# A change to a kernel

A Trainium2 kernel in raw Bass. Each change is traced through the code before it is run; then its result is given, and at the end why.

## The inputs

From the reference program:

~~~python
D_MODEL = 1024
BATCH = 1
SEQ = 128
DEPTH = 1
DEC_BATCH = 1
DEC_SEQ = 512
PAST_LEN = 256
GRID_W = 64
D_CONV = 512
CONV_K = 31
D_MLSTM = 512
N_HEADS = 4
HEAD_DIM = D_MLSTM // N_HEADS
CHUNK = 64
N_GROUPS = 4
EXPERTS_PER_GROUP = 4
N_EXPERTS = N_GROUPS * EXPERTS_PER_GROUP
TOP_K_IN_GROUP = 2
D_EXPERT = 256
N_ADA = 6
EPS = 1e-6
N_IN = 2 * D_CONV + 4 * D_MLSTM + 4 * N_HEADS + 2 * D_MODEL
kernel_name = 'hybrid_conv_mlstm_hmoe_diffusion_step'
_drawn_inputs = setup_inputs
def setup_inputs(seed: int = 0) -> dict:
    key = jax.random.key(seed)
    ks = jax.random.split(key, 32)
    nrm = lambda k, shape, s: jax.random.normal(k, shape, jnp.float32) * s
    D = D_MODEL
    f_bias = jnp.linspace(3.0, 6.0, N_HEADS, dtype=jnp.float32)
    gate_sel = jnp.array([0.0, 1.0], jnp.float32)[None, None, :, None]
    b_gates = nrm(ks[12], (DEPTH, 2, 2, N_HEADS), 0.1) + gate_sel * f_bias
    return {
        'x_prompt': nrm(ks[0], (BATCH, SEQ, D), 1.0),
        'x_sample': nrm(ks[1], (DEC_BATCH, DEC_SEQ, D), 1.0),
        'state_C': nrm(ks[2], (DEC_BATCH, DEPTH, 2, N_HEADS, HEAD_DIM, HEAD_DIM), 0.3),
        'state_n': nrm(ks[3], (DEC_BATCH, DEPTH, 2, N_HEADS, HEAD_DIM), 0.3),
        'state_m': nrm(ks[4], (DEC_BATCH, DEPTH, 2, N_HEADS), 0.5),
        'c': nrm(ks[5], (DEC_BATCH, D), 1.0),
        'c_ctx': nrm(ks[6], (D,), 1.0),
        'norm1_g': 1.0 + nrm(ks[7], (DEPTH, D), 0.05),
        'w_ada': nrm(ks[8], (DEPTH, D, N_ADA * D), 0.5 * D ** -0.5),
        'b_ada': nrm(ks[9], (DEPTH, N_ADA * D), 0.02),
        'w_in': nrm(ks[10], (DEPTH, D, N_IN), D ** -0.5),
        'b_in': nrm(ks[11], (DEPTH, N_IN), 0.02),
        'b_gates': b_gates,
        'w_dw': nrm(ks[13], (DEPTH, CONV_K, D_CONV), CONV_K ** -0.5),
        'b_dw': nrm(ks[14], (DEPTH, D_CONV), 0.02),
        'conv_ln_g': 1.0 + nrm(ks[15], (DEPTH, D_CONV), 0.05),
        'conv_ln_b': nrm(ks[16], (DEPTH, D_CONV), 0.02),
        'w_conv_out': nrm(ks[17], (DEPTH, D_CONV, D), D_CONV ** -0.5),
        'mlstm_hn_g': 1.0 + nrm(ks[18], (DEPTH, D_MLSTM), 0.05),
        'w_mlstm_out': nrm(ks[19], (DEPTH, D_MLSTM, D), D_MLSTM ** -0.5),
        'w_o': nrm(ks[20], (DEPTH, D, D), D ** -0.5),
        'norm2_g': 1.0 + nrm(ks[21], (DEPTH, D), 0.05),
        'w_rg': nrm(ks[22], (DEPTH, D, N_GROUPS), D ** -0.5),
        'b_rg': nrm(ks[23], (DEPTH, N_GROUPS), 0.01),
        'w_re': nrm(ks[24], (DEPTH, D, N_EXPERTS), D ** -0.5),
        'b_re': nrm(ks[25], (DEPTH, N_EXPERTS), 0.01),
        'w_e_gate': nrm(ks[26], (DEPTH, N_EXPERTS, D, D_EXPERT), D ** -0.5),
        'w_e_up': nrm(ks[27], (DEPTH, N_EXPERTS, D, D_EXPERT), D ** -0.5),
        'w_e_down': nrm(ks[28], (DEPTH, N_EXPERTS, D_EXPERT, D), D_EXPERT ** -0.5),
        'norm_final_g': 1.0 + nrm(ks[29], (D,), 0.05),
    }
def setup_inputs(seed=0):
    import zlib
    import numpy as np
    out = dict(_drawn_inputs(seed))
    spreads = {}
    factors = {'state_C': 8.0,
     'state_n': 8.0,
     'state_m': 8.0,
     'b_dw': 8.0,
     'conv_ln_g': 6.649,
     'conv_ln_b': 7.014,
     'mlstm_hn_g': 8.0,
     'norm2_g': 2.88,
     'b_rg': 8.0,
     'b_re': 7.197}
    for name, (base, spread) in spreads.items():
        noise = np.random.default_rng([zlib.crc32(name.encode()), seed]).standard_normal(out[name].shape)
        drawn = base * np.exp(spread * noise) if base else spread * noise
        out[name] = __import__('jax').numpy.asarray(drawn.astype(out[name].dtype))
    for name, factor in factors.items():
        out[name] = (out[name] * factor).astype(out[name].dtype)
    return out
~~~

## The kernel

This version passes the check below. Parts that the changes do not touch are left out, as marked.

~~~python
from contextlib import ExitStack
import concourse.bass as bass
from concourse import mybir
P = 128
D = 1024
KT = D // P
TP, TL = 128, 512
T = TP + TL
NT = T // P
HALF = T // 2
H, HD = 4, 128
DI = H * HD
# ... lines 13 to 22 left out
NE, GE, NG = 16, 4, 4
DE = 256
CAP = P
# ... lines 26 to 28 left out
NB = NE + OVER
NS = NB + NB % 2
FILL = (NS - NE) // 2
# ... lines 32 to 42 left out
MUL, ADD, SUB, MAX, MIN = ALU.mult, ALU.add, ALU.subtract, ALU.max, ALU.min
# ... lines 44 to 103 left out
def build(nc, a, out):
# ... lines 105 to 113 left out
    y_d = nc.dram_tensor("y_d", [NS * CAP, D], F32, kind="Internal").ap()
    ident = keep("ident", [P, P])
# ... lines 116 to 128 left out
    rms = keep("rms", [P, 32])
# ... lines 130 to 194 left out
    x2 = place("x2", 0, [P, NT, D])
# ... lines 196 to 212 left out
    slot_i = place("slot_i", R0 + 3 * K + 128, [P, NS], I32)
    expert_i = place("expert_i", R0 + 4 * K + 640, [P, NS], I32)
# ... lines 215 to 218 left out
    ob = place("ob", 59 * K, [P, 2, NT, 2, NS], BF16)
    obh = place("obh", 62 * K, [P, 2, NT, NS])
    orow = place("orow", 64 * K, [P, NS - NE, NE])
# ... lines 222 to 237 left out
    bg2 = place("bg2", R0 + 5 * K, [P, 2, D])
    gfb = place("gfb", R0 + 13 * K, [P, D])
    ya = place("ya", 20 * K, [P, NT, D])
    yb = place("yb", 40 * K, [P, NT, D])
    yo = place("yo", 60 * K, [P, NT, D])
    fsq = place("fsq", 84 * K, [P, D])
# ... lines 244 to 246 left out
    psum = top.enter_context(nc.psum_tensor("psum", [P, 8, 512], F32))
    flat = psum[:, :, :].rearrange("p b n -> p (b n)")
# ... lines 249 to 311 left out
    y_act, y_dve = sem("y_act"), sem("y_dve")
    y_st = [sem(f"y_st{i}") for i in range(2)]
    yg_in = [sem(f"yg_in{i}") for i in range(NT)]
    f_scaled, f_both, f_gated, f_sum, f_ss, f_inv, f_rstd, f_out = (
        sem(n) for n in ("f_scaled", "f_both", "f_gated", "f_sum", "f_ss", "f_inv", "f_rstd", "f_out"))
# ... lines 317 to 337 left out
    def head_psum(h):
        at = (6, 4)[h % 2] * 512
        return flat[:, at:at + T]
# ... lines 341 to 359 left out
    def split_matmuls(pe, dst, pairs):
        n = 3 * len(pairs)
        k = 0
        for lh, ll, rh, rl in pairs:
# ... lines 364 to 380 left out
    def routing(dve, then):
# ... lines 382 to 415 left out
        then(dve.tensor_scalar(qc, pc, float(CAP), None, ALU.is_ge))
        for k in range(2, -(-T // CAP)):
            then(dve.scalar_tensor_tensor(out=qc, in0=pc, scalar=float(k * CAP), in1=qc, op0=ALU.is_ge, op1=ADD))
# ... lines 419 to 425 left out
        then(dve.scalar_tensor_tensor(out=place_in, in0=q, scalar=-float(CAP), in1=pos, op0=MUL, op1=ADD))
# ... lines 427 to 437 left out
        then(dve.tensor_tensor(obh[:, :, :, :].rearrange("p i t n -> p (i t) n"),
                               iota[:, 0:NS].unsqueeze(1).to_broadcast([P, 2 * NT, NS]), flat2(2, NS), ALU.is_equal))
        dve.tensor_scalar(ob[:, :, :, 0, :], obh[:, :, :, :], tokcol[:, :], None, MUL)
        for i in range(2):
            ins = dve.tensor_tensor(ob[:, i, :, 1, :], obh[:, i, :, :], over(iota[:, 0:NT], NS), MUL)
        ins.then_inc(hots, 1)
        dve.wait_ge(rt_pe, 2)
        then(dve.tensor_copy(r1[:, 16, 0:2 * NS], psum[:, 6, 0:2 * NS]))
        then(dve.scalar_tensor_tensor(out=r1[:, 17, 0:NS], in0=r1[:, 16, NS:2 * NS], scalar=float(P), in1=r1[:, 16, 0:NS],
                                      op0=MUL, op1=ADD))
        dve.tensor_copy(slot_i[:, :], r1[:, 17, 0:NS]).then_inc(slots, 1)
        then(dve.scalar_tensor_tensor(out=pair_of(6), in0=pair_of(2), scalar=float(CAP), in1=pair_of(4), op0=MUL, op1=ADD))
        dve.tensor_copy(row_i[:, :, :].rearrange("p t i -> p i t"), pair_of(6))
        dve.wait_ge(rt_exp, 2)
        then(dve.tensor_reduce(col(7), rexp[0], AX, ADD))
        then(dve.reciprocal(col(7), col(7)))
        then(dve.tensor_scalar(col(8), r1[:, 1, 0:NT], 1.0, None, ADD))
        then(dve.reciprocal(col(8), col(8)))
        then(dve.tensor_tensor(wgt[:, :, 0], col(7), col(8), MUL))
        then(dve.tensor_tensor(wgt[:, :, 1], wgt[:, :, 0], r1[:, 1, 0:NT], MUL))
        over_e = r1[:, 17, 0:NS - NE]
        then(dve.tensor_tensor(orow[:, :, :], iota[:, 0:NS - NE].unsqueeze(2).to_broadcast([P, NS - NE, NE]),
                               incl.unsqueeze(1).to_broadcast([P, NS - NE, NE]), ALU.is_ge))
        then(dve.tensor_reduce(over_e, orow[:, :, :], AX, ADD))
        then(dve.tensor_scalar(over_e, over_e, float(NE - 1), None, MIN))
        dve.tensor_copy(expert_i[:, 0:NE], iota[:, 0:NE])
        dve.tensor_copy(expert_i[:, NE:NS], over_e)
        odds, pairs = r1[:, 18, 0:(NS - NE) // 2], r1[:, 18, 8:9]
        then(dve.tensor_scalar(odds, iota[:, 0:NS - NE:2], incl[:, NE - 1:NE], None, ALU.is_lt))
        then(dve.tensor_reduce(pairs, odds, AX, ADD))
        dve.tensor_copy(pairs_i[:, :], pairs).then_inc(tables, 1)
    def pair_count(eng):
        eng.wait_ge(tables, 1)
        return eng.value_load(pairs_i[0:1, 0:1], min_val=0, max_val=(NS - NE) // 2) + NE // 2
    def over_pairs(eng, pairs, body):
        body(0, True, False)
        with eng.Fori(1, pairs - 1) as j:
            body(j, False, False)
        body(pairs - 1, False, True)
    def experts_pool(pool):
        pool.wait_ge(h2_st, 16 * NT)
        pool.wait_ge(slots, 1)
        def carry(n, ap):
            pool.tensor_tensor(tick[:, n:n + 1], ap, ap, ADD)
        def gather(j, s, count):
            pool.tensor_copy(slot_b[:, s:s + 1], slot_i[:, bass.ds(count, 1)]).then_inc(slot_set, 1)
            pool.wait_ge(slot_set, count + 1)
            carry(0, slot_b[:, s:s + 1])
            pool.indirect_dma_start(out=xg[:, s, :], out_offset=None, in_=h2_d,
                                    in_offset=bass.IndirectOffsetOnAxis(ap=slot_b[:, s:s + 1], axis=0),
                                    bounds_check=T - 1).then_inc(xg_in[s], 16)
        def next_x(j, s, b):
            pool.wait_ge(xt_done, 2 * b - 2)
            carry(1, slot_i[:, 0:1])
            gather(j, s, b)
        def body(j, ahead, last=False):
            for s in range(2):
                b = 2 * j + s
                if s < ahead:
                    next_x(j + 1 + s, 1 - s, b + 3)
                if last and s == 1:
                    continue
                pool.wait_ge(d_hi, b + 1)
                pool.tensor_tensor(down_l[s][:, 0, :], down_raw[s][:, 0, :], down_h[:, s, :].bitcast(F32),
                                   SUB).then_inc(d_lo, 1)
        gather(0, 0, 0)
        gather(0, 1, 1)
        pairs = pair_count(pool)
        next_x(1, 0, 2)
        body(0, 2)
        with pool.Fori(1, pairs - 2) as j:
            body(j, 2)
        body(pairs - 2, 1)
        body(pairs - 1, 0, True)
        for i in range(2):
            pool.wait_ge(y_st[i], 16 * (pairs + FILL))
        carry(2, row_i[:, 0, 0:1])
        for t in range(NT):
            for i, buf in enumerate((ya, yb)):
                pool.indirect_dma_start(out=buf[:, t, :], out_offset=None, in_=y_d,
                                        in_offset=bass.IndirectOffsetOnAxis(ap=row_i[:, t, i:i + 1], axis=0),
                                        bounds_check=NS * CAP - 1).then_inc(yg_in[t], 16)
    block = top.enter_context(nc.Block())
    @block.sync
    def _(sp):
        for t in range(NT):
            src = a["x_prompt"][0] if t == 0 else a["x_sample"][0, (t - 1) * P:t * P, :]
            sp.dma_start(x5[:, t, :], src).then_inc(x_in[t], 16)
        for g in LOAD_ORDER:
            kind, i = UNITS[g]
            src = wsrc(kind, i)
            if RING <= g < NRAW_ADA:
                sp.dma_start(chunk(w_more, g % RING, src.shape[1]), src).then_inc(more_in[g % RING], 16)
                continue
            if g >= NRAW_ADA:
                chunk_used(sp, g - (NRAW_ADA if g < NRAW_ADA + RING else RING))
            sp.dma_start(chunk(w_raw, g % RING, src.shape[1]), src).then_inc(raw_in[g % RING], 16)
            n = g - 2 * NRAW_ADA
            if 0 <= n < NS - NE:
                sp.dma_start(y_d[(NE + n) * CAP:(NE + n + 1) * CAP, :],
                             a["x_sample"][0, (n % (NT - 1)) * P:(n % (NT - 1) + 1) * P, :]).then_inc(y_st[n % 2], 16)
            if g >= NRAW_ADA + RING and UNITS[g - RING][0] == "ada":
                ada = UNITS[g - RING][1]
                sp.wait_ge(z_free, TILE_AT["ada", ada] + 1)
                for v in range(2):
                    sp.dma_start(mod_d[NGRP * v:NGRP * (v + 1), (ada - 8) * 256:(ada - 7) * 256],
                                 modrow[v:P:GRP, :]).then_inc(mod_st, 16)
        def gate_up(s, b, pick, first):
            for c, name in enumerate(("w_e_gate", "w_e_up")):
                slot = 2 * s + c
                if first:
                    chunk_used(sp, G0 - RING + slot)
                else:
                    sp.wait_ge(gu_done, b - 1)
                sp.dma_start(chunk(w_raw, slot, KT), pick(a[name], "(p k) n -> p k n")).then_inc(raw_in[slot], 16)
        def down_weights(s, b, pick, first):
            if not first:
                sp.wait_ge(e_used, b - 1)
            sp.dma_start(chunk(down_raw[s], 0, 2), pick(a["w_e_down"], "(k p) n -> p k n")).then_inc(down_in[s], 16)
        def own(b):
            return lambda w, rows: w[0, b, :, :].rearrange(rows, p=P)
        def by_table(b):
            e = sp.value_load(expert_i[0:1, bass.ds(b, 1)], min_val=0, max_val=NE - 1)
            return lambda w, rows: w[0, bass.ds(e, 1), :, :].rearrange("a " + rows.replace("k n", "(a k) n"), p=P)
        def h2_store(t):
            sp.wait_ge(h2_dve, t + 1)
            sp.dma_start(h2_d[t * P:(t + 1) * P, :], h2[:, t, :]).then_inc(h2_st, 16)
        gate_up(0, 0, own(0), True)
        for t in range(3):
            h2_store(t)
        gate_up(1, 1, own(1), True)
        for t in range(3, NT):
            h2_store(t)
        sp.wait_ge(slots, 1)
        sp.wait_ge(h2_st, 16 * NT)
        sp.wait_ge(y_st[0], 16 * FILL)
        sp.wait_ge(y_st[1], 16 * FILL)
        down_weights(0, 0, own(0), True)
        gate_up(0, 2, own(2), False)
        down_weights(1, 1, own(1), True)
        gate_up(1, 3, own(3), False)
        down_weights(0, 2, own(2), False)
        pairs = pair_count(sp)
        with sp.Fori(2, pairs) as j:
            for s in range(2):
                b = 2 * j + s
                gate_up(s, b, by_table(b), False)
                down_weights(1 - s, b - 1, by_table(b - 1), False)
        down_weights(1, 2 * pairs - 1, by_table(2 * pairs - 1), False)
        for t in range(NT):
            sp.wait_ge(f_out, t + 1)
            dst = out["y_prompt"][0] if t == 0 else out["y_sample"][0, (t - 1) * P:t * P, :]
            sp.dma_start(dst, yo[:, t, :]).then_inc(f_st, 16)
        sp.wait_ge(f_st, 16 * NT)
    @block.gpsimd
    def _(pool):
        def diagonal(t):
            pool.affine_select(out=t[:, :], in_=t[:, :], compare_op=ALU.not_equal, fill=1.0, base=0,
                               pattern=[[-1, P]], channel_multiplier=1).then_inc(consts, 1)
        pool.memset(ident[:, :], 0.0).then_inc(consts, 1)
        pool.wait_ge(consts, 1)
        diagonal(ident)
# ... lines 600 to 629 left out
    def _(pe):
        def turn(dst, src, n=P):
            return pe.transpose(dst, src, ident[0:n, 0:n])
# ... lines 633 to 673 left out
        def turn_tokens(kind, h):
# ... lines 675 to 679 left out
            for t in range(NT):
                mm = turn(flat[:, 4 * 512 + t * P:4 * 512 + (t + 1) * P], src[:, t * P:(t + 1) * P])
            mm.then_inc(turn_done, 1)
        def gates_turn():
# ... lines 684 to 686 left out
            for t in range(NT):
                turn(flat[:, 4 * 512 + t * P:4 * 512 + (t + 1) * P], gz[:, 4, t * P:(t + 1) * P])
            for t in range(NT):
                turn(psum[:, 6, t * 64:(t + 1) * 64], gz[0:64, 3, t * P:(t + 1) * P], 64)
            for ci, (h, d) in enumerate(CHAINS):
                col = 64 + 32 * d + h
                mm = pe.matmul(psum[:, 7, ci * NT:(ci + 1) * NT], ident[64:128, col:col + 1].to_broadcast([64, P]),
                               gz[64:128, 4, (0 if d else P - 1):T:P], start=True, stop=True)
            mm.then_inc(gate_pe, 1)
        def exponents(ci):
# ... lines 697 to 699 left out
            row = ident[0:64, 32 * d + h:32 * d + h + 1].to_broadcast([64, P])
# ... lines 701 to 704 left out
        def scores(ci):
# ... lines 706 to 708 left out
            for t in range(NT):
                mm = pe.matmul(flat[:, 6 * 512 + t * P:6 * 512 + (t + 1) * P], kt[:, h, t * P:(t + 1) * P],
# ... lines 711 to 886 left out
                                       stop=(k == KT - 1 and x == 2))
                mm.then_inc(wo_done, 1)
                if half and t >= 2:
                    turn_h2(t - 2)
                if half and t >= 3:
                    logits(t - 3)
        turn_h2(3)
        logits(2)
        logits(3)
        turn_h2(4)
        logits(4)
        pe.wait_ge(lgt_done, NT)
        for t in range(NT):
            mm = pe.matmul(psum[:, 7, t * 20:(t + 1) * 20], lgt[:, t, :], pick[:, 0:20], start=True, stop=True)
        mm.then_inc(lg_done, 1)
        pe.wait_ge(picked, 1)
        for t in range(NT):
            for s in range(t):
                pe.matmul(psum[:, 5, t * NE:(t + 1) * NE], onesb[:, :], picks[:, s, :], start=(s == 0), stop=False)
            pe.matmul(psum[:, 5, t * NE:(t + 1) * NE], upper[:, :], picks[:, t, :], start=(t == 0), stop=True)
        for t in range(NT):
            mm = pe.matmul(psum[:, 5, NT * NE:(NT + 1) * NE], onesb[:, :], picks[:, t, :], start=(t == 0),
                           stop=(t == NT - 1))
        mm.then_inc(rt_pe, 1)
        pe.wait_ge(hots, 1)
        for n in range(2 * NT):
            mm = pe.matmul(psum[:, 6, 0:2 * NS], oa[:, n // NT, n % NT, :], ob[:, n // NT, n % NT, :, :],
                           start=(n == 0), stop=(n == 2 * NT - 1))
        mm.then_inc(rt_pe, 1)
        def turn_x(j, s, b):
            pe.wait_ge(xg_in[s], 16 * j + 16)
            for q in range(2):
                if not (isinstance(b, int) and b == 0):
                    pe.wait_ge(x_lo, 2 * b + q - 1)
                for k in range(4):
                    mm = turn(psum[:, 2 + q, k * P:(k + 1) * P], xg[:, s, 4 * q + k:D:KT])
                mm.then_inc(xt_done, 1)
        def turn_act(b, first=False):
            pe.wait_ge(act_done, b + 1)
            if not first:
                pe.wait_ge(a_lo, b)
            for j in range(2):
                mm = turn(psum[:, 4, j * P:(j + 1) * P], act_[:, j * P:(j + 1) * P])
            mm.then_inc(at_done, 1)
        def down(s, b, first=False):
            wh, wl = down_h[:, s, :], down_l[s][:, 0, :]
            pe.wait_ge(a_lo, b + 1)
            pe.wait_ge(d_lo, b + 1)
            if not first:
                pe.wait_ge(y_act, b)
                pe.wait_ge(y_dve, b)
            for q in range(2):
                cols = lambda w, j: w[:, j * D + q * 512:j * D + (q + 1) * 512]
                mm = split_matmuls(pe, psum[:, 5 + q, :],
                                   [(ah[:, j, :], al[:, j, :], cols(wh, j), cols(wl, j)) for j in range(2)])
            mm.then_inc(e_used, 1)
        turn_x(0, 0, 0)
        pairs = pair_count(pe)
        def body(j, first, last):
            for s in range(2):
                b = 2 * j + s
                start = first and s == 0
                if not start:
                    turn_act(b - 1, first and s == 1)
                if not (last and s == 1):
                    turn_x(j + s, 1 - s, b + 1)
                wh, wl = w_h[:, 2 * s:2 * s + 2, :], w_l[:, 2 * s:2 * s + 2, :]
                pe.wait_ge(e_lo, 2 * b + 2)
                pe.wait_ge(x_lo, 2 * b + 2)
                both = lambda w, k: w[:, :, k * DE:(k + 1) * DE]
                split_matmuls(pe, psum[:, s, :], [(xh[:, s, k, :], xl[:, s, k, :], both(wh, k), both(wl, k))
                                                  for k in range(KT)]).then_inc(gu_done, 1)
                if not start:
                    down(1 - s, b - 1, first and s == 1)
        over_pairs(pe, pairs, body)
        turn_act(2 * pairs - 1)
        down(1, 2 * pairs - 1)
    @block.scalar
    def _(act):
        def raw_hi(g):
            raw_landed(act, g)
            if g < NRAW_ADA + RING:
                chunk_used(act, g - RING)
            act.activation(w_h[:, g % RING, :], w_raw[:, g % RING, :], ACT.Copy).then_inc(hi_done, 1)
        pair = lambda tile, rows=slice(0, P): psum[rows, 2 * (tile % 2):2 * (tile % 2) + 2, 0:HALF]
        halves = lambda ap: ap.rearrange("p (q n) -> p q n", q=2)
        for row, src in VROWS:
            n = src.shape[0] // P
            act.dma_start(vrow[row:row + n, :], src.rearrange("(r p) -> r p", p=P)).then_inc(
                c_in if row in (V_CTX, V_C) else vec_in, 16)
        act.dma_start(drow[:, :], a["w_dw"][0].rearrange("k (c p) -> (k c) p", p=P)).then_inc(vec_in, 16)
        act.dma_start(wgr[:, :, :], a["w_in"][0, :, C_IF:C_MA].rearrange("(k p) n -> p k n", p=P)).then_inc(gw_in, 16)
        act.wait_ge(zeroed, 1)
        act.wait_ge(pe_start, 1)
        act.activation(cs[:, :, 0:2], psum[:, 7, 128:144].rearrange("p (v k) -> p k v", v=2), ACT.Silu).then_inc(cs_done, 1)
        for t in range(NT):
            act.wait_ge(x_in[t], 16)
            act.activation(junk[:, t, :], x5[:, t, :], ACT.Square, accum_out=rms[:, t:t + 1]).then_inc(x_ss, 1)
        act.wait_ge(cols_done, 1)
        act.wait_ge(x_inv, 1)
        act.activation(rms[:, 8:8 + NT], rms[:, 8:8 + NT], ACT.Sqrt).then_inc(x_rstd, 1)
        def gate_inputs():
            act.wait_ge(consts, 6)
            for d in range(2):
                for f in range(2):
                    rows = slice(32 * d, 32 * d + H)
                    c = C_IF + 8 * d + 4 * f
                    act.dma_start(gbias[rows, 2 * f:2 * f + 1], a["b_in"][0, c:c + H].rearrange("(h o) -> h o", o=1)).then_inc(gate_in, 16)
                    act.dma_start(gbias[rows, 2 * f + 1:2 * f + 2], a["b_gates"][0, d, f].rearrange("(h o) -> h o", o=1)).then_inc(gate_in, 16)
                act.dma_start(m0[rows, :], a["state_m"][0, 0, d].rearrange("(h o) -> h o", o=1)).then_inc(gate_in, 16)
            act.wait_ge(gw_in, 16)
            for d in range(2):
                for f in range(2):
                    act.activation(wgh[:, :, 64 * f + 32 * d:64 * f + 32 * d + H],
                                   wgr[:, :, 8 * d + 4 * f:8 * d + 4 * f + H], ACT.Copy).then_inc(wg_hi, 1)
        def input_turned(t):
            for q in range(2):
                n = 2 * t + q
                act.wait_ge(xt_turned, n + 1)
                act.activation(xt[:, 4 * q:4 * q + 4, t * P:(t + 1) * P],
                               psum[:, 1 + 2 * (n % 2), :].rearrange("p (k n) -> p k n", k=4), ACT.Copy).then_inc(xt_free, 1)
        def load_state(ci):
            h, d = CHAINS[ci]
            if ci >= 2:
                act.wait_ge(num_done, NT * (ci - 2) + 2)
            act.dma_start(cn0[:, ci % 2, 0:HD], a["state_C"][0, 0, d, h]).then_inc(state_in[ci % 2], 16)
            act.dma_start(cn0[:, ci % 2, HD:HD + 1], a["state_n"][0, 0, d, h].rearrange("(p o) -> p o", o=1)).then_inc(state_in[ci % 2], 16)
        def turned(kind, h):
            n = h if kind == "v" else H + h
            act.wait_ge(turn_done, n + 1)
            src = flat[:, 4 * 512:4 * 512 + T].rearrange("p (t n) -> p t n", t=NT)
            dst = vtok[:, h, :, 0:HD] if kind == "v" else ktok[:, h, :, :]
            act.activation(dst, src, ACT.Copy).then_inc(turn_free, 1)
        def gates():
            act.wait_ge(gate_abs, 1)
            act.activation(gz[0:64, 2, :], gz[0:64, 2, :], ACT.Exp, scale=-1.0).then_inc(act_step, 1)
            act.wait_ge(act_step, 1)
            act.activation(gz[0:64, 2, :], gz[0:64, 2, :], ACT.Ln, bias=1.0).then_inc(gate_ln, 1)
        def gates2():
            act.wait_ge(gate_max, 1)
            for d in range(2):
                act.dma_start(out["new_m"][0, 0, d].rearrange("(h o) -> h o", o=1),
                              mend[32 * d:32 * d + H, :]).then_inc(m_st, 16)
            act.activation(gz[64:128, 4, :], gz[0:64, 1, :], ACT.Exp)
            act.activation(gz[0:64, 3, :], gz[0:64, 3, :], ACT.Exp, scale=-1.0).then_inc(gate_rows, 1)
        def state_out(ci):
            h, d = CHAINS[ci]
            act.wait_ge(num_done, NT * ci + 1)
            act.dma_start(out["new_C"][0, 0, d, h], cout[:, 0:HD]).then_inc(cout_st, 16)
            act.dma_start(out["new_n"][0, 0, d, h].rearrange("(p o) -> p o", o=1),
                          cout[:, HD:HD + 1]).then_inc(cout_st, 16)
        def high_part(g, part):
            cols = slice(part * (CH // 2), (part + 1) * (CH // 2))
            raw_landed(act, g)
# ... lines 1041 to 1049 left out
        def chain(ci):
# ... lines 1051 to 1064 left out
            if d == 0:
# ... lines 1066 to 1068 left out
                act.activation(st[:, :], flat[:, 6 * 512:6 * 512 + T], ACT.Copy).then_inc(st_free, 1)
# ... lines 1070 to 1084 left out
        def evacuate(tile, kind, i):
# ... lines 1086 to 1164 left out
            elif kind == "gmb":
                act.wait_ge(o_done, H)
                z(sgb[:, i, :], ACT.Sigmoid, V_BMB)
                if i == 0:
                    act.wait_ge(ln_cent, CT)
                    for c in range(CT):
                        if c >= 2:
                            act.wait_ge(ln_pe, c)
                        act.activation(lsq[:, c % 2, :], conv[:, accp(c), 0:YW], ACT.Square).then_inc(ln_sq, 1)
# ... lines 1174 to 1180 left out
        for g, (kind, i) in enumerate(UNITS):
# ... lines 1182 to 1210 left out
            if kind == "wc":
# ... lines 1212 to 1214 left out
                if i == 1:
                    act.wait_ge(ab_done, 16)
                    for t in range(NT):
                        src = a["x_prompt"][0] if t == 0 else a["x_sample"][0, (t - 1) * P:t * P, :]
                        act.dma_start(x2[:, t, :], src).then_inc(x2_in, 16)
# ... lines 1220 to 1227 left out
        for t in range(NT):
            act.wait_ge(x2_done, t + 1)
            act.activation(hsqr[:, :], x2[:, t, :], ACT.Square, accum_out=rms[:, 16 + t:17 + t]).then_inc(h2_ss, 1)
            act.wait_ge(h2_inv, t + 1)
            act.activation(rms[:, 24 + t:25 + t], rms[:, 24 + t:25 + t], ACT.Sqrt).then_inc(h2_rstd, 1)
            if t >= 2:
                h2_out(act, t - 2)
            if t >= 3:
                logits_out(act, t - 3)
        h2_out(act, 3)
        logits_out(act, 2)
        logits_out(act, 3)
        h2_out(act, 4)
        logits_out(act, 4)
        for c in range(2):
            w_hi(0, 0, c)
        for n in range(2):
            act.wait_ge(rt_x, n + 1)
            src = rexp[n]
            act.activation(src, src, ACT.Exp).then_inc(rt_exp, 1)
        def x_high(s, b, q, first=False):
            act.wait_ge(xt_done, 2 * b + q + 1)
            if not first:
                act.wait_ge(gu_done, b - 1)
            act.activation(xh[:, s, 4 * q:4 * q + 4, :], psum[:, 2 + q, :].rearrange("p (k n) -> p k n", k=4),
                           ACT.Copy).then_inc(x_hi, 1)
        def a_high(b, first=False):
            act.wait_ge(at_done, b + 1)
            if not first:
                act.wait_ge(e_used, b)
            act.activation(ah[:, :, :], psum[:, 4, 0:DE].rearrange("p (j n) -> p j n", j=2), ACT.Copy).then_inc(a_hi, 1)
        def y_left(s, j, b, first=False):
            act.wait_ge(e_used, b + 1)
            if not first:
                act.wait_ge(y_st[s], 16 * (j + FILL))
            act.activation(yy[:, s, 0:512], psum[:, 5, :], ACT.Copy).then_inc(y_act, 1)
        def store_y(s, b):
            act.wait_ge(y_act, b + 1)
            act.wait_ge(y_dve, b + 1)
            act.dma_start(y_d[bass.ds(b * CAP, CAP), :], yy[:, s, :]).then_inc(y_st[s], 16)
        for q in range(2):
            x_high(0, 0, q, True)
        act.wait_ge(h2_st, 16 * NT)
        act.wait_ge(y_st[0], 16 * FILL)
        act.wait_ge(y_st[1], 16 * FILL)
        load_mod(act, 3, bg2, gate2_in)
        act.dma_start(gfb[:, :], a["norm_final_g"].rearrange("(o n) -> o n", o=1).to_broadcast([P, D])).then_inc(gate2_in, 16)
        pairs = pair_count(act)
        def body(j, first, last):
            for s in range(2):
                b = 2 * j + s
                start = first and s == 0
                if not start:
                    a_high(b - 1, first)
                if not (last and s == 1):
                    for q in range(2):
                        x_high(1 - s, b + 1, q, start)
                if not first:
                    store_y(s, b - 2)
                if not (last and s == 1):
                    for c in range(2):
                        w_hi(1 - s, j + s, c)
                act.wait_ge(gu_done, b + 1)
                if not start:
                    act.wait_ge(act_done, b)
                act.activation(sil[:, :], psum[:, s, 0:DE], ACT.Silu).then_inc(sil_done, 1)
                w_hi(s, j, 2)
                if not start:
                    y_left(1 - s, j if s else j - 1, b - 1, first)
        over_pairs(act, pairs, body)
        a_high(2 * pairs - 1)
        store_y(0, 2 * pairs - 2)
        y_left(1, pairs - 1, 2 * pairs - 1)
        store_y(1, 2 * pairs - 1)
        for t in range(NT + 1):
            if t < NT:
                act.wait_ge(yg_in[t], 32)
                act.activation(ya[:, t, :], ya[:, t, :], ACT.Copy, scale=wgt[:, t, 0:1]).then_inc(f_scaled, 1)
            if t:
                n = t - 1
                act.wait_ge(f_sum, n + 1)
                act.activation(fsq[:, :], yo[:, n, :], ACT.Square, accum_out=rms[:, n:n + 1]).then_inc(f_ss, 1)
                act.wait_ge(f_inv, n + 1)
                act.activation(rms[:, 8 + n:9 + n], rms[:, 8 + n:9 + n], ACT.Sqrt).then_inc(f_rstd, 1)
        act.wait_ge(cout_st, 32 * len(CHAINS))
        act.wait_ge(m_st, 32)
    @block.vector
    def _(dve):
        steps = [0]
        def then(ins):
            steps[0] += 1
            ins.then_inc(dve_step, 1)
            dve.wait_ge(dve_step, steps[0])
        dve.memset(cs[:, :, :], 0.0).then_inc(zeroed, 1)
        dve.wait_ge(consts, 2)
        dve.tensor_reduce(pick[:, :], ident[:, :].rearrange("p (j v) -> p v j", j=NGRP), AX, ADD).then_inc(pick_done, 1)
        dve.wait_ge(pe_start, 2)
        dve.tensor_copy(vcol[:, :], psum[:, 6, 128:128 + NV])
        dve.tensor_copy(taps[:, :], psum[:, 6, 256:256 + CK * CT]).then_inc(cols_done, 1)
        dve.wait_ge(cols_done, 1)
        dve.tensor_scalar(bqs[:, :], vcol[:, V_BQ:V_BQ + CT], QS, None, MUL)
        dve.wait_ge(x_ss, NT)
        then(dve.tensor_scalar(rms[:, 8:8 + NT], rms[:, 0:NT], 1.0 / D, EPS, MUL, ADD))
        dve.reciprocal(rms[:, 8:8 + NT], rms[:, 8:8 + NT]).then_inc(x_inv, 1)
        dve.wait_ge(x_rstd, 1)
        for t in range(NT):
            dve.tensor_scalar(x5[:, t, :], x5[:, t, :], rms[:, 8 + t:9 + t], None, MUL).then_inc(x_scaled, 1)
        def early_low(n):
            g = EARLY_LOW[n]
            dve.wait_ge(hi_done, halved(g))
            dve.tensor_tensor(w_l[:, g % RING, :], w_raw[:, g % RING, :], w_h[:, g % RING, :].bitcast(F32),
                              SUB).then_inc(lo_early, 1)
        dve.wait_ge(xt_free, 2 * NT)
        for k in range(KT):
            if k == KT - 2:
                early_low(0)
            if k % 2 == 0:
                i, ks = k // 2, slice(k, k + 2)
                dve.wait_ge(tiny_done, 2 * i + 2)
                vec = lambda base: vcol[:, base + k:base + k + 2].unsqueeze(2).to_broadcast([P, 2, 2])
                mods = psum[:, 4 + i, 0:8].rearrange("p (m k v) -> p m k v", m=2, k=2)
                dve.tensor_tensor(sh1[:, ks, :], mods[:, 0, :, :], vec(V_BSH), ADD)
                then(dve.tensor_tensor(sc1[:, ks, :], mods[:, 1, :, :], vec(V_BSC), ADD))
                then(dve.scalar_tensor_tensor(out=sc1[:, ks, :], in0=sc1[:, ks, :], scalar=1.0, in1=vec(V_G1),
                                              op0=ADD, op1=MUL))
            for v, cols in ((0, slice(0, TP)), (1, slice(TP, T))):
                ins = dve.tensor_scalar(xt[:, k, cols], xt[:, k, cols], sc1[:, k, v:v + 1], sh1[:, k, v:v + 1], MUL, ADD)
            ins.then_inc(h_mod, 1)
            dve.wait_ge(h_hi, k + 1)
            dve.tensor_tensor(hl[:, k, :], xt[:, k, :], hh[:, k, :].bitcast(F32), SUB).then_inc(h_lo, 1)
        early_low(1)
        dve.wait_ge(gate_in, GATE_IN)
        dve.tensor_tensor(gsum[:, :], gbias[:, 0:4:2], gbias[:, 1:4:2], ADD).then_inc(gsum_done, 1)
        dve.wait_ge(wg_hi, 4)
        for d in range(2):
            for f in range(2):
                dst = slice(64 * f + 32 * d, 64 * f + 32 * d + H)
                dve.tensor_tensor(wgl[:, :, dst], wgr[:, :, 8 * d + 4 * f:8 * d + 4 * f + H],
                                  wgh[:, :, dst].bitcast(F32), SUB).then_inc(wg_lo, 1)
        def conv_input(c):
            dve.wait_ge(z_free, TILE_AT["a", c] + 1)
            dve.tensor_tensor(conv[:, c, U0:U0 + TP], at[:, c % 2, 0:TP], sgt[:, c % 2, 0:TP], MUL)
            dve.tensor_tensor(lat(c, U1), at[:, c % 2, TP:T].rearrange("p (r w) -> p r w", w=GW),
                              sgt[:, c % 2, TP:T].rearrange("p (r w) -> p r w", w=GW), MUL).then_inc(u_done, 1)
        taken, last_tap, left_psum = [0], [0] * CT, [0] * CT
        acc_psum = flat[:, 6 * 512:6 * 512 + YW]
        def conv_taps(*taps_of):
            for n in range(max(last - first for _, first, last in taps_of)):
                for c, first, last in taps_of:
                    k = first + n
                    if k >= last:
                        continue
                    src = conv[:, c, k:k + YW]
                    before = acc_psum if k < PSUM_TAPS[c] else conv[:, accp(c), 0:YW]
                    after = acc_psum if k < PSUM_TAPS[c] - 1 else conv[:, accp(c), 0:YW]
                    w = taps[:, k * CT + c:k * CT + c + 1]
                    if k == 0:
                        if c:
                            dve.wait_ge(conv_step, left_psum[c - 1])
                        ins = dve.tensor_scalar(after, src, w, vcol[:, V_BDW + c:V_BDW + c + 1], MUL, ADD)
# ... lines 1388 to 1437 left out
        turned = flat[:, 4 * 512:4 * 512 + T].rearrange("p (t n) -> p t n", t=NT)
# ... lines 1439 to 1587 left out
        then(dve.tensor_tensor(tmp[:, 0, 0:P], ident[:, :], iota[:, :], MUL))
# ... lines 1589 to 1591 left out
        dve.wait_ge(mod_in, 16 * 6)
        def add_mixed(n):
            half, t = n // NT, n % NT
            v, cols = min(t, 1), slice(half * 512, (half + 1) * 512)
            dve.wait_ge(wo_done, n + 1)
            dve.tensor_tensor(tmp[:, n % 2, :], psum[:, n % 4, :], bg1[:, v, cols], MUL).then_inc(wo_free, 1)
            dve.wait_ge(wo_free, n + 1)
            ins = dve.tensor_tensor(x2[:, t, cols], x2[:, t, cols], tmp[:, n % 2, :], ADD)
            ins.then_inc(x2_done if half else dve_step, 1)
            if half == 0:
                steps[0] += 1
        for n in range(NT):
            add_mixed(n)
            if n == 1:
                late_low("wo", 2)
            if n == 2:
                late_low("wo", 3)
        for t in range(NT):
            add_mixed(NT + t)
            v = min(t, 1)
            dve.wait_ge(h2_ss, t + 1)
            then(dve.tensor_scalar(rms[:, 24 + t:25 + t], rms[:, 16 + t:17 + t], 1.0 / D, EPS, MUL, ADD))
            dve.reciprocal(rms[:, 24 + t:25 + t], rms[:, 24 + t:25 + t]).then_inc(h2_inv, 1)
            dve.wait_ge(h2_rstd, t + 1)
            then(dve.scalar_tensor_tensor(out=h2[:, t, :], in0=x2[:, t, :], scalar=rms[:, 24 + t:25 + t],
                                          in1=bsc[:, v, :], op0=MUL, op1=MUL))
            dve.tensor_tensor(h2[:, t, :], h2[:, t, :], bsh[:, v, :], ADD).then_inc(h2_dve, 1)
        def w_lo(s, b, c):
            dve.wait_ge(e_hi, 2 * b + c + 1)
            dve.tensor_tensor(w_l[:, 2 * s + c, :], w_raw[:, 2 * s + c, :], w_h[:, 2 * s + c, :].bitcast(F32),
                              SUB).then_inc(e_lo, 1)
        dve.wait_ge(late_in, 16 * 4)
        dve.wait_ge(lg_done, 1)
        then(dve.tensor_tensor(lg[:, :, :], psum[:, 7, 0:NT * 20].rearrange("p (t n) -> p t n", t=NT),
                               rb[:, :].unsqueeze(1).to_broadcast([P, NT, 20]), ADD))
        routing(dve, then)
        def x_low(s, b, q):
            dve.wait_ge(x_hi, 2 * b + q + 1)
            dve.tensor_tensor(xl[:, s, 4 * q:4 * q + 4, :], psum[:, 2 + q, :].rearrange("p (k n) -> p k n", k=4),
                              xh[:, s, 4 * q:4 * q + 4, :].bitcast(F32), SUB).then_inc(x_lo, 1)
        def a_low(b):
            dve.wait_ge(a_hi, b + 1)
            dve.tensor_tensor(al[:, :, :], psum[:, 4, 0:DE].rearrange("p (j n) -> p j n", j=2), ah[:, :, :].bitcast(F32),
                              SUB).then_inc(a_lo, 1)
        def y_right(s, j, b, first=False):
            dve.wait_ge(e_used, b + 1)
            if not first:
                dve.wait_ge(y_st[s], 16 * (j + FILL))
            dve.tensor_copy(yy[:, s, 512:D], psum[:, 6, :]).then_inc(y_dve, 1)
        for c in range(2):
            w_lo(0, 0, c)
        x_low(0, 0, 0)
        x_low(0, 0, 1)
        pairs = pair_count(dve)
        def body(j, first, last):
            for s in range(2):
                b = 2 * j + s
                start = first and s == 0
                if not start:
                    a_low(b - 1)
                if not (last and s == 1):
                    for q in range(2):
                        x_low(1 - s, b + 1, q)
                    w_lo(1 - s, b + 1, 0)
                dve.wait_ge(sil_done, b + 1)
                if not start:
                    dve.wait_ge(at_done, b)
                dve.tensor_tensor(act_[:, :], psum[:, s, DE:2 * DE], sil[:, :], MUL).then_inc(act_done, 1)
                if not (last and s == 1):
                    w_lo(1 - s, b + 1, 1)
                if not start:
                    y_right(1 - s, j if s else j - 1, b - 1, first)
        over_pairs(dve, pairs, body)
        dve.wait_ge(d_hi, 2 * pairs)
        dve.tensor_tensor(down_l[1][:, 0, :], down_raw[1][:, 0, :], down_h[:, 1, :].bitcast(F32), SUB).then_inc(d_lo, 1)
        a_low(2 * pairs - 1)
        y_right(1, pairs - 1, 2 * pairs - 1)
        dve.wait_ge(gate2_in, 48)
        for t in range(NT + 1):
            if t < NT:
                v = min(t, 1)
                dve.wait_ge(f_scaled, t + 1)
                dve.scalar_tensor_tensor(out=yo[:, t, :], in0=yb[:, t, :], scalar=wgt[:, t, 1:2], in1=ya[:, t, :],
                                         op0=MUL, op1=ADD).then_inc(f_both, 1)
                dve.wait_ge(f_both, t + 1)
                dve.tensor_tensor(yo[:, t, :], yo[:, t, :], bg2[:, v, :], MUL).then_inc(f_gated, 1)
                dve.wait_ge(f_gated, t + 1)
                dve.tensor_tensor(yo[:, t, :], yo[:, t, :], x2[:, t, :], ADD).then_inc(f_sum, 1)
            if t:
                n = t - 1
                dve.wait_ge(f_ss, n + 1)
                then(dve.tensor_scalar(rms[:, 8 + n:9 + n], rms[:, n:n + 1], 1.0 / D, EPS, MUL, ADD))
                dve.reciprocal(rms[:, 8 + n:9 + n], rms[:, 8 + n:9 + n]).then_inc(f_inv, 1)
                dve.wait_ge(f_rstd, n + 1)
                dve.scalar_tensor_tensor(out=yo[:, n, :], in0=yo[:, n, :], scalar=rms[:, 8 + n:9 + n], in1=gfb[:, :],
                                         op0=MUL, op1=MUL).then_inc(f_out, 1)
    top.close()
_INS = ["x_prompt", "x_sample", "state_C", "state_n", "state_m", "c", "c_ctx", "norm1_g", "w_ada", "b_ada", "w_in", "b_in",
        "b_gates", "w_dw", "b_dw", "conv_ln_g", "conv_ln_b", "w_conv_out", "mlstm_hn_g", "w_mlstm_out", "w_o", "norm2_g",
        "w_rg", "b_rg", "w_re", "b_re", "w_e_gate", "w_e_up", "w_e_down", "norm_final_g"]
_OUTS = [("y_prompt", (1, TP, D)), ("y_sample", (1, TL, D)), ("new_C", (1, 1, 2, H, HD, HD)), ("new_n", (1, 1, 2, H, HD)),
         ("new_m", (1, 1, 2, H))]
def kernel(**inputs):
    import numpy as np
    import concourse.bacc as bacc
    from concourse.bass_utils import run_bass_kernel_spmd
    nc = bacc.Bacc("TRN2", target_bir_lowering=False, num_devices=1)
    arrays, a, out = {}, {}, {}
    for name in _INS:
        x = np.ascontiguousarray(inputs[name])
        arrays[f"in_{name}"] = x
        a[name] = nc.dram_tensor(f"in_{name}", x.shape, mybir.dt.from_np(x.dtype), kind="ExternalInput").ap()
    for name, shape in _OUTS:
        out[name] = nc.dram_tensor(f"out_{name}", shape, F32, kind="ExternalOutput").ap()
    build(nc, a, out)
    r = run_bass_kernel_spmd(nc, [arrays], core_ids=[0])
    return tuple(r.results[0][f"out_{name}"] for name, _ in _OUTS)
~~~

## The check

Each version is built for the chip and then run in the instruction-level simulator with its race detector on. The run must end, and the outputs must be finite and agree with the reference within bounds. A version can fail by a data race, a semaphore race, a deadlock, NaN or inf, wrong values, a read of memory that it has not written, or a refusal by the build. The simulator fills memory that was never written with NaN and refuses most reads of bytes that still belong to an earlier tile. The race detector takes semaphore waits and drains, with what follows from them, as order. Queue order serves between TensorE's matmuls and transposes, except in the row-tile case below; on another engine it does not order a compute instruction's write after an earlier compute instruction's read, whatever the distance. It also counts as data races, when nothing orders them, two engines on one PSUM bank and 32-partition quadrant, reads included; two matmuls from different row tiles of one tiling mode into one bank and quadrant; and two Pool instructions in which different Q7 cores both read or both write the same 16 partitions, the cores being counted from each operand's start partition. A wait on an engine's compute instruction covers its earlier compute instructions. Most reads of SBUF or PSUM bytes last written under another tensor's name are refused, padding included.

## Change 1, to the kernel above

~~~diff
--- before.py
+++ after.py
@@ -516,7 +516,7 @@
             for i, buf in enumerate((ya, yb)):
                 pool.indirect_dma_start(out=buf[:, t, :], out_offset=None, in_=y_d,
                                         in_offset=bass.IndirectOffsetOnAxis(ap=row_i[:, t, i:i + 1], axis=0),
-                                        bounds_check=NS * CAP - 1).then_inc(yg_in[t], 16)
+                                        bounds_check=NS * CAP - 1, compute_op=ADD).then_inc(yg_in[t], 16)
     block = top.enter_context(nc.Block())
     @block.sync
     def _(sp):
~~~

### Trace

1. The diff has one hunk, in `experts_pool`, on the last ten gathers of the Pool queue. `compute_op=ADD` is added to the `pool.indirect_dma_start` that fills `buf[:, t, :]` from `y_d` through `row_i[:, t, i:i + 1]`. Touched: `ya`, `yb` as destinations, `y_d` as source, `row_i`, and semaphores `yg_in[t]`. Shapes, bounds and increments stay as they were.

2. Is the operand legal? `ADD` is bound by `MUL, ADD, SUB, MAX, MIN = ALU.mult, ALU.add, ...`, so it is an ALU op name. The Trainium skill's DMA page ties per-element accumulate to the software path issued from GpSimd, and this DMA is issued from `pool`. `buf` is placed without a dtype, as is the float32 `x2`, and `y_d` is F32, so no cast appears in the printed lines. Nothing printed gives a ground for a build refusal.

3. What does the DMA now do? Before the change each gather only writes its 128 rows of 1024 floats. With accumulate, the destination is read, the gathered row is added, and the sum is written; the DMA rules page of the Trainium skill says the accumulate reads its destination and writes it later. So `ya[:, t, :]` and `yb[:, t, :]` each acquire a new read, before the first Activation or Vector read of them.

4. Trips by hand. t=0, i=0: destination is `ya[:, 0, :]`, bytes 20K to 24K of each partition if K is 1024. t=0, i=1: `yb[:, 0, :]`, 40K to 44K. t=2: `ya` 28K to 32K and `yb` 48K to 52K. t=4: `ya` 36K to 40K and `yb` 56K to 60K. The ten ranges are disjoint, so no gather accumulates onto another gather's result, and there is no lost update among them. `yg_in[t]` still climbs by 16 twice, and `act.wait_ge(yg_in[t], 32)` still matches. No hang and no semaphore change.

5. Who writes those bytes under the names `ya` and `yb` before the gather? A search of the printed lines: `act.activation(ya[:, t, :], ya[:, t, :], ACT.Copy, scale=...)` comes after `yg_in[t]` at 32, so after both gathers of that t. `yb` appears only as `in0=yb[:, t, :]` in the Vector tail, a read after `f_scaled`. There is no memset of either buffer in the printed code. The declarations `place("ya", 20 * K, ...)` and `place("yb", 40 * K, ...)` only name addresses. Some Pool, Activation and Vector lines are left out, so a zeroing there cannot be excluded by sight.

6. Could such a zeroing exist anyway? In the starting version the gather overwrites the whole destination: 128 partitions, one index each, 1024 columns. A prior clearing would serve nothing there. Within `experts_pool`, which is printed whole, the lines between the last `body` and the gathers are the two `y_st` waits and `carry(2, row_i[:, 0, 0:1])`, and `carry` writes only `tick`.

7. What do the bytes hold? These addresses are an overlay: `x2` sits at 0, and places at explicit offsets recur with different lifetimes, as `ob` at 59K reaching into the last KiB of `yb`. `ob` is declared `[P, 2, NT, 2, NS]` BF16 at 59K, and the routing code writes it. So `yb[:, 4, :]` at 56K to 60K contains bytes last written as `ob`, and the matmuls into `psum[:, 6, 0:2 * NS]` read them from there. That overlap is visible in the printed lines. The other bytes are either another tensor's or never written.

8. Is there a race as well? Writes of `ob` precede `hots`, which precedes the second `rt_pe`, `slots` and all expert work, so the new read of those bytes is ordered after them. The earlier users of the remaining bytes already had to be ordered before the plain write, and that also orders the read, since both belong to the same instruction. This suspicion closes.

9. Even if the read were let through, the result would be the gathered row plus leftovers. `yo` would then carry `wgt` times that residue, giving wrong values or NaN in `y_prompt` and `y_sample`. Those outcomes come after the read itself.

10. Weighing: the accumulating gather for t=0 reads `ya[:, 0, :]`, which nothing printed has written under that name, on every schedule; the same holds for `yb`. The check refuses most reads of SBUF bytes unwritten or last written under another name. The forecast is that refusal at the first final gather, with NaN or wrong values as lesser possibilities.

Verdict before the run: it reads memory that it has not written, or goes out of bounds (chance of passing: 3 in 100).

### Result

The version read memory that it had not written, or went out of bounds.

~~~text
RuntimeError: Attempt to read data for sbuf tensor ya (id: 216) accessed memory that's potentially conflicting with
  - down_h (line 138, 
~~~

## Trying a fix

Step 10 found it. The message refuses a read of `ya` (id 216) over bytes still counted as `down_h` (line 138; the rest is cut), because `compute_op=ADD` reads its destination. Both `ya` and `yb` must be zeroed after the `y_st` waits and before the gathers.

~~~diff
--- before.py
+++ after.py
@@ -311,4 +311,5 @@
         sem(n) for n in ("gu_done", "sil_done", "act_done", "at_done", "a_hi", "a_lo"))
     y_act, y_dve = sem("y_act"), sem("y_dve")
+    y_clear = sem("y_clear")
     y_st = [sem(f"y_st{i}") for i in range(2)]
     yg_in = [sem(f"yg_in{i}") for i in range(NT)]
@@ -512,4 +513,7 @@
         for i in range(2):
             pool.wait_ge(y_st[i], 16 * (pairs + FILL))
+        for buf in (ya, yb):
+            pool.memset(buf[:, :, :], 0.0).then_inc(y_clear, 1)
+        pool.wait_ge(y_clear, 2)
         carry(2, row_i[:, 0, 0:1])
         for t in range(NT):
~~~

The two memsets write all of `ya` and `yb` under their own names, and the wait for 2 orders them before every accumulating gather, so each sum is zero plus the row. They follow the same `y_st` waits that ordered the old plain writes after the expert work. The new risks are one more semaphore and a simulator that may treat an accumulating gather differently from a plain one. Both look small. Chance of passing: 88 in 100.

The patched version passed the check.

The run confirms that zeroing `ya` and `yb` under their own names before the gathers makes them valid; the patched version was not run on a chip. The patch cures the fault and keeps all ten accumulating gathers. `pool.wait_ge(y_clear, 2)` holds even the t=0 pair until both whole buffers are cleared. No run tested the memset of `yb` alone.

## Why change 1 failed

The deciding rule comes from the check: most reads of SBUF or PSUM bytes last written under another tensor's name are refused, and the message shows that this one is. That an accumulate reads its destination comes from the Trainium skill's DMA page. Before the change, the plain gathers overwrote every byte they named, so the earlier contents were never read.

A chip would be harmed: it would add whatever `down_h` and the other earlier tenants left there to the gathered rows, and the outputs would be wrong (not run).

The trace in hindsight. The forecast was right, by the right cause. Step 5 decided it, with the new read that step 3 supplied. Step 7 looked for the earlier tenant and named `ob` under `yb`; the message names `down_h` under `ya`, whose placement is in left-out lines, so that tenant could not be read off. Steps 4 and 7 rest on K being 1024, which is not printed. Step 7 also says that bytes of `yb[:, 4, :]` were last written as `ob`; the printed lines show that `ob` was written there, but not that no tensor placed in left-out lines was written over it later. Step 5 left open a clearing in unseen lines; the refusal settles that none gave `ya` valid contents there. Step 8 overstates one order: `hots` does not precede all expert work, since the sync queue issues `gate_up(0, 0, own(0), True)` and the Activation queue issues `w_hi(0, 0, c)` with no printed wait on `slots` or `rt_pe` before them. Its conclusion stands, because the Pool queue waits for `slots` before any gather.

To carry over. When a DMA gains an accumulate operand, treat its destination as an input: find who wrote those bytes, under that name, before the DMA. In a hand-placed overlay where a plain gather used to overwrite them, there may be no such writer.
